# A change to a kernel

A Trainium2 kernel in raw Bass. Each change is traced through the code before it is run; then its result is given, and at the end why.

## The inputs

From the reference program:

~~~python
D_MODEL = 1024
BATCH = 1
SEQ = 1024
DEPTH = 2
GRID_W = 64
CTX_LEN = 256
N_EVEN = (DEPTH + 1) // 2
N_ODD = DEPTH // 2
EPS = 1e-6
ROPE_BASE = 10000.0
BLOCK = 128
F_GROUPS = 4
F_GROUP_DIM = 128
F_WIDTH = F_GROUPS * F_GROUP_DIM
MLA_HEADS = 8
MLA_NOPE = 64
MLA_ROPE = 32
MLA_V = 64
MLA_Q_RANK = 384
MLA_KV_RANK = 256
MLA_WIDTH = MLA_HEADS * MLA_V
MLA_SCALE = 1.0 / math.sqrt(MLA_NOPE + MLA_ROPE)
EVEN_SPLITS = (F_WIDTH, F_WIDTH, MLA_Q_RANK, MLA_KV_RANK, MLA_ROPE, MLA_WIDTH)
EVEN_IN = sum(EVEN_SPLITS)
KV_COL0 = 2 * F_WIDTH + MLA_Q_RANK
KV_COL1 = KV_COL0 + MLA_KV_RANK + MLA_ROPE
EVEN_OUT = F_WIDTH + MLA_WIDTH
GQA_HEADS = 16
GQA_KV_HEADS = 4
GQA_GROUP = GQA_HEADS // GQA_KV_HEADS
GQA_HEAD_DIM = 64
WINDOW = 128
GQA_Q = GQA_HEADS * GQA_HEAD_DIM
GQA_KV = GQA_KV_HEADS * GQA_HEAD_DIM
GQA_WIDTH = GQA_Q
GQA_SCALE = 1.0 / math.sqrt(GQA_HEAD_DIM)
ODD_SPLITS = (GQA_Q, GQA_KV, GQA_KV, GQA_WIDTH)
ODD_IN = sum(ODD_SPLITS)
N_EVEN_2 = (DEPTH + 1) // 2
def setup_inputs(seed=0):
    out = dict(first_inputs(seed))
    for name, value in second_inputs(seed + 1).items():
        if name != "x":
            out[name + "_2"] = value
    return out
def setup_inputs(seed=0):
    import zlib
    import numpy as np
    out = dict(_drawn_inputs(seed))
    spreads = {}
    factors = {'norm_g': 7.305,
     'e_q_norm': 8.0,
     'e_kv_norm': 8.0,
     'o_sink': 8.0,
     'lru_b_a_2': 64.0,
     'lru_b_x_2': 49.539}
    for name, (base, spread) in spreads.items():
        noise = np.random.default_rng([zlib.crc32(name.encode()), seed]).standard_normal(out[name].shape)
        drawn = base * np.exp(spread * noise) if base else spread * noise
        out[name] = __import__('jax').numpy.asarray(drawn.astype(out[name].dtype))
    for name, factor in factors.items():
        out[name] = (out[name] * factor).astype(out[name].dtype)
    return out
~~~

## The kernel

This version passes the check below. Parts that the changes do not touch are left out, as marked.

~~~python
from contextlib import ExitStack
import math
import numpy as np
import concourse.bass as bass
from concourse import mybir
F32 = mybir.dt.float32
F32R = mybir.dt.float32r
BF16 = mybir.dt.bfloat16
U32 = mybir.dt.uint32
ALU = mybir.AluOpType
ACT = mybir.ActivationFunctionType
AX_X = mybir.AxisListType.X
P = 128
D = 1024
KT = D // P
S = 1024
CTX = 256
NL, NCT = S // P, CTX // P
NT = NL + NCT
COLS = S + CTX
# ... lines 21 to 30 left out
SH, SD = 8, 64
S_SCALE = SD ** -0.5
HH = 4
LRU_AFTER = (2, 5, 8, 11)
LEVELS = 7
# ... lines 36 to 47 left out
NCB = 266
CS_WIN, CS_STRICT, NCS = 0, 256, 384
TAB = 1024
def shape_constants():
    f = np.float32
    i = np.arange(P)
    base, stage = np.zeros((P, NCB), f), np.zeros((P, NCS), f)
# ... lines 55 to 84 left out
    for m in range(LEVELS):
        size = P >> m
# ... lines 87 to 102 left out
        self.own, self.ins, self.sem = own, ins, None
    def then_inc(self, sem, n):
        self.ins.then_inc(sem, n)
        self.own.count[sem.name] = self.own.count.get(sem.name, 0) + n
        self.sem, self.at = sem, self.own.count[sem.name]
        return self
# ... lines 109 to 120 left out
def build(nc, A, out):
    with ExitStack() as ctx:
# ... lines 123 to 132 left out
        HT = sb("HT", [P, KT * COLS])
# ... lines 134 to 140 left out
        MOD = sb("MOD", [P, 2, 24, 2])
        ASC = sb("ASC", [P, 2, KT, 2])
# ... lines 143 to 150 left out
        def work(off, n):
            return WORK[:, off:off + n]
# ... lines 153 to 155 left out
        GB = [work(6144, 1024), work(7168, 1024)]
# ... lines 157 to 176 left out
        ev = {"act": sem("act_evicted"), "dve": sem("dve_evicted")}
        act_step = sem("act_step")
# ... lines 179 to 182 left out
        s_ready = sem("s_ready")
        p_ready = sem("p_ready")
        s_free = sem("s_free")
        dve_to_pe = sem("dve_to_pe")
# ... lines 187 to 199 left out
        decay_ready = sem("decay_ready")
        logs_ready = sem("logs_ready")
        units, by_index, n_by = {}, [], {"act": 0, "dve": 0}
        ring = {"size": BANKS, "next": 0}
        last_in_bank = [None] * BANKS
        def bank_is_free(pe, bank):
            if last_in_bank[bank] is not None:
                by, n = last_in_bank[bank]
                pe.wait_ge(ev[by], n)
# ... lines 209 to 212 left out
        def open_unit(pe, key, by):
            assert key not in units, key
            bank = ring["next"]
            ring["next"] = (bank + 1) % ring["size"]
            n_by[by] += 1
            bank_is_free(pe, bank)
            units[key] = (len(by_index), by, n_by[by], bank)
            by_index.append(key)
            last_in_bank[bank] = (by, n_by[by])
            return PS[:, bank * 512:(bank + 1) * 512]
# ... lines 223 to 226 left out
        def take(eng, key, by):
            assert units[key][1] == by, (key, by)
            return view(eng, key)
        def pe_read(eng, key):
            eng.wait_ge(unit_ready, units[key][0] + 1)
        def landed(eng, *keys):
            for key in keys:
                _, b, n, _ = units[key]
                eng.wait_ge(ev[b], n)
# ... lines 236 to 260 left out
        for name, c0 in (("g_gate0", 1536), ("g_gate1", 2048), ("g_kv", 1024), ("g_q0", 0), ("g_q1", 512)):
# ... lines 262 to 264 left out
        for name, c0 in (("r_gate", 1024), ("r_qk", 0), ("r_v", 512), ("s_gate", 3072), ("s_q", 1536),
                         ("s_k", 2048), ("s_v", 2560)):
# ... lines 267 to 269 left out
        for name, c0 in (("l_x", 2048), ("l_gate", 2560), ("h_gate", 1536), ("h_f", 512), ("h_q", 0), ("h_i", 1024)):
# ... lines 271 to 301 left out
        stick = Att("stick", [(t, h) for t in range(NL) for h in range(SH)],
                    len(mla.jobs) + len(gqa.jobs), 1024, 3, 3)
        def n_keys(att, t):
            if att is mla:
                return CTX if t < NCT else COLS
            if att is gqa:
                return CTX + P * (min(t + 2, NL) - max(t - 1, 0))
            return P * (t + 1)
        def score_at(att, j):
            o = att.bank0 * 512 + (j % att.bufs) * att.wide
            return PS[:, o:o + att.wide]
# ... lines 313 to 320 left out
        mla.P = [work(3840, 1280), work(5120, 1280)]
        mla.PT = [work(6400, 1280), work(15616, 1280)]
        mla.O = [work(16896, 512), work(17408, 512)]
        gqa.P = [work(11776, 640), work(12416, 640)]
        gqa.PT = [work(13056, 640), work(13696, 640)]
        gqa.O = [work(14336, 1024), work(15360, 1024)]
        stick.P = [HT[:, 2048:3072], HT[:, 3072:4096]]
        stick.PT = [HT[:, 4096:5120], HT[:, 5120:6144]]
        stick.O = [HT[:, 8192:8704], HT[:, 8704:9216]]
# ... lines 330 to 333 left out
        QN = work(12800, 768)
# ... lines 335 to 340 left out
        KT1 = HT[:, :].rearrange("p (h c) -> p h c", h=MH)
# ... lines 342 to 364 left out
        SQT = work(5888, 4096).rearrange("p (k c) -> p k c", k=4)
        SKT = work(9984, 4096).rearrange("p (k c) -> p k c", k=4)
        SV = work(14080, 4096).rearrange("p (t n) -> p t n", t=NL)
        SA = [HT[:, 0:1024], HT[:, 1024:2048]]
        SR, SSP = [HT[:, 6144:7168], HT[:, 9216:10240]], HT[:, 7168:8192]
        HQ = work(0, 4096).rearrange("p (t h c) -> p t h c", t=NL, h=HH)
        HB = work(4096, 4096).rearrange("p (t h c) -> p t h c", t=NL, h=HH)
        HV = work(8192, 4096).rearrange("p (t n) -> p t n", t=NL)
        LXW = S + CONV - 1
        LX = work(12288, LT * LXW).rearrange("p (k c) -> p k c", k=LT)
        XC = work(0, 4096).rearrange("p (k c) -> p k c", k=LT)
        LR = [work(8192, 1024), work(9216, 1024)]
        LTH, LM = work(10240, 1024), work(11264, 1024)
# ... lines 378 to 386 stand in the diff
        HON = HT[:, 9216:9728]
        HJ = HT[:, 9728:9856]
        NS = LEVELS + 2
        GW = TABL[:, :].rearrange("p (g c) -> p g c", g=8)
        def heads4(ap, n=4):
            return ap.rearrange("p (h c) -> p h c", h=n)
        block = ctx.enter_context(nc.Block())
        @block.tensor
        def _(pe):
            mm = nc.tensor.matmul
# ... lines 397 to 403 left out
            def project_t(key, w, f, c0, c1, by, k_rows=KT, src=None, m=P):
                bank = open_unit(pe, key, by)
# ... lines 406 to 410 left out
            def project_n(key, t, w, f0, f1, by, k_rows=KT, src=None):
                bank = open_unit(pe, key, by)
# ... lines 413 to 417 left out
            def transposes(key, ins_, by, m=P):
                bank = open_unit(pe, key, by)
# ... lines 420 to 427 left out
            bank = open_unit(pe, "vc", "dve")
# ... lines 429 to 500 left out
            def attention(att, q_ready, operands, values, prep):
                J = len(att.jobs)
                set_ring(pe, att.bank0)
                for j in range(att.steps):
                    if j < J:
                        t, h = att.jobs[j]
                        if h == 0:
                            q_ready(t)
                        if att is stick:
                            if j >= att.bufs:
                                pe.wait_ge(s_free, j - att.bufs + 1)
                        elif j >= att.bufs:
                            pe.wait_ge(p_ready, att.base + j - att.bufs + 1)
                        operands(j, t, h, score_at(att, j)).then_inc(s_ready, 1)
                        prep(t, h)
                    jj = j - att.lag - 2
                    if 0 <= jj < J:
                        t, h = att.jobs[jj]
                        n = n_keys(att, t) // P
                        for k in range((n + 3) // 4):
                            landed(pe, ("pt", att.name, jj, k))
                        bank = open_unit(pe, ("pv", att.name, jj), "dve")
                        for q in range(n):
                            last = mm(bank[:, 0:64], att.PT[jj % 2][:, q * P:(q + 1) * P], values(t, h, q),
                                      start=q == 0, stop=q == n - 1)
                        finish_unit(last)
                    jj = j - att.lag - 1
                    if 0 <= jj < J:
                        t, h = att.jobs[jj]
                        pe.wait_ge(p_ready, att.base + jj + 1)
                        n = n_keys(att, t) // P
                        for k, q in enumerate(range(0, n, 4)):
                            transposes(("pt", att.name, jj, k),
                                       [att.P[jj % 2][:, (q + r) * P:(q + r + 1) * P] for r in range(min(4, n - q))],
                                       "act" if k % 2 == 0 else "dve")
                    jj = j - att.lag - 3
                    if 0 <= jj < J and (jj == J - 1 or att.jobs[jj + 1][1] == 0):
                        t, _ = att.jobs[jj]
                        landed(pe, ("pv", att.name, jj))
                        o = att.O[t % 2]
                        for k in range(o.shape[1] // 512):
                            transposes(("ot", att.name, t, k), [o[:, (4 * k + r) * P:(4 * k + r + 1) * P] for r in range(4)], "dve")
                set_ring(pe, BANKS)
# ... lines 544 to 792 left out
            def stick_scores(j, t, h, sc):
# ... lines 794 to 798 left out
                mm(sc[:, c:c + P], q, SKT[r:r + 64, h // 2, c:c + P], start=True, stop=False)
                return mm(sc[:, c:c + P], ID_BF, STRICT_BF, start=False, stop=True)
            for name in ("s_q", "s_k"):
# ... lines 802 to 806 left out
            attention(stick, lambda t: None, stick_scores, lambda t, h, q: SV[:, q, h * SD:(h + 1) * SD],
                      lambda t, h: None)
            for t in range(NL):
                landed(pe, ("ot", "stick", t, 0))
            pe.sem_inc(layer_done, 1)
            boundary(3, "r_out")
            def lru_gates(ct):
                pe.wait_ge(gw_in, 16 * 16)
                pe.wait_ge(dve_to_pe, 4 + ct)
                for gate in range(2):
                    for half in range(2):
                        bank = open_unit(pe, ("lg", ct, gate, half), "act")
# ... lines 819 to 831 left out
            w = weights(pe, "h_i")
            for t in range(NL):
                project_n(("hv", t), t + NCT, w, 0, 512, "act" if t % 2 else "dve")
            pe.wait_ge(unit_ready, len(by_index))
            end_chunk("h_i")
            pe.sem_inc(layer_done, 1)
            def hg_level(t, m):
                if m == LEVELS:
                    if t == 0:
                        pe.wait_ge(dve_to_pe, 8)
# ... lines 842 to 850 stand in the diff
            def hg_out(t):
                pe.wait_ge(dve_to_pe, 8 + (t + 1) * (LEVELS + 1))
                transposes(("hkn", t), [HKD[:, h * P:(h + 1) * P] for h in range(HH)], "act")
                for m in range(LEVELS + 1):
                    landed(pe, ("hl", t, m))
                if t:
                    landed(pe, ("hkv", t - 1))
                bank = open_unit(pe, ("ho", t), "dve")
                for h in range(HH):
                    last = mm(bank[:, h * P:(h + 1) * P], HAT[t % 2][:, h * P:(h + 1) * P], HV[:, t, h * P:(h + 1) * P],
# ... lines 861 to 864 left out
            def hg_state(t):
                landed(pe, ("hkn", t))
                bank = open_unit(pe, ("hkv", t), "dve")
# ... lines 868 to 872 left out
            for t in range(NL + 1):
                after = {1: hg_out, 2: hg_state, 3: lambda t: (landed(pe, ("ho", t)), head_pairs_out("h", t, HON))}
                if t < NL:
                    hg_level(t, LEVELS)
                for m in range(LEVELS):
# ... lines 878 to 885 left out
        def _(act):
# ... lines 887 to 889 left out
            def link(ins):
                ins.then_inc(act_step, 1)
            def from_dve():
                got[0] += 1
                act.wait_ge(to_act, got[0])
            def give(ins):
                ins.then_inc(to_dve, 1)
# ... lines 897 to 923 left out
            def x_evict(b, i):
                c = slice(i * P, (i + 1) * P)
                bank = take(act, ("xt", b, i, 0), "act")
                for q in range(4):
                    if b < 2:
                        j = 0 if i >= NCT else 1
                        ins = f(HTv[:, q, c], bank[:, q * P:(q + 1) * P], ACT.Identity,
                                scale=ASC[:, b, q, j:j + 1], bias=MOD[:, b, q, j:j + 1])
# ... lines 932 to 934 left out
                ins.then_inc(ev["act"], 1)
            def y_rows(b, i):
                n = bound_at[b, i]
                for half in range(2):
                    bank = take(act, ("y", b, i, half), "act")
                    f(JUNK[:, 0:512], bank, ACT.Square, accum_out=SM[:, 4 + half:5 + half])
                    f(YB[n % 2][:, half * 512:(half + 1) * 512], bank, ACT.Copy).then_inc(ev["act"], 1)
                from_dve()
                give(f(SM[:, 7:8], SM[:, 6:7], ACT.Sqrt, scale=1.0 / D, bias=EPSC[:, :]))
            def boundary(b):
                tiles = [i for bb, i in bounds if bb == b]
                def high_parts(i):
                    c = slice(i * P, (i + 1) * P)
                    f(HTR[:, :, c], MIXT[:, :, c], ACT.Copy).then_inc(mix_high, 1)
                if b:
                    act.wait_ge(layer_done, closes[b])
                    high_parts(tiles[0])
                    for half in range(2):
                        w = weights(act, f"{out_chunks[b]}{half}")
                        for k in range(KT):
                            f(WHI[half][:, k, :], w[:, k, :], ACT.Copy).then_inc(w_high, 1)
# ... lines 956 to 970 left out
            def silu_gate(name, kt0, groups):
                for c0, c1 in groups:
                    for q in range(4):
                        bank = take(act, (name, q, c0), "act")
                        f(MIXT[:, kt0 + q, c0:c1], bank[:, 0:c1 - c0], ACT.Silu).then_inc(ev["act"], 1)
            def copy_unit(key, dst, n, rows=P):
                bank = take(act, key, "act")
                f(dst, bank[0:rows, 0:n] if len(dst.shape) == 2 else bank[0:rows, 0:n].rearrange("p (h c) -> p h c", h=dst.shape[1]),
                  ACT.Copy).then_inc(ev["act"], 1)
            def attention(att, logs, weigh, prep):
                J = len(att.jobs)
                for j in range(att.steps):
                    jj = j - att.lag
                    if 0 <= jj < J:
                        if jj >= 2:
                            pe_read(act, ("pt", att.name, jj - 2, (n_keys(att, att.jobs[jj - 2][0]) - 1) // 512))
                        weigh(jj)
                    if j < J:
                        prep(*att.jobs[j])
                    if logs and 0 <= j - 1 < J:
                        logs(j - 1)
                    jj = j - att.lag - 1
                    if 0 <= jj < J:
                        n = n_keys(att, att.jobs[jj][0])
                        for k, c in enumerate(range(0, n, 512)):
                            if k % 2 == 0:
                                m = min(512, n - c)
                                copy_unit(("pt", att.name, jj, k), att.PT[jj % 2][:, c:c + m], m)
# ... lines 999 to 1014 left out
            for n, (tag, ka) in enumerate([("l", k) for k in range(NL)] + [("c", k) for k in range(NCT)]):
# ... lines 1016 to 1018 left out
                for gp in range(2):
                    bank = take(act, ("fp", tag, ka, gp), "act")
                    f(FP[n % 2][:, 2 * gp:2 * gp + 2, :, :].rearrange("p g r c -> p (g r c)"), bank, ACT.Copy).then_inc(ev["act"], 1)
            for n in range(NT + 1):
# ... lines 1023 to 1027 left out
                if n:
# ... lines 1029 to 1031 left out
                    bank = take(act, ("kvt", t), "act")
                    f(KVAT[:, :, c], bank[:, 0:256].rearrange("p (k c) -> p k c", k=2), ACT.Copy)
                    f(KPT[64:96, c], bank[64:96, 256:384], ACT.Copy).then_inc(ev["act"], 1)
            for h in range(1, MH, 2):
                for c0, c1 in TG:
                    copy_unit(("kt", h, c0), KT1[0:64, h, c0:c1], c1 - c0, rows=64)
            for t in range(1, NT, 2):
                copy_unit(("vm", t), VM[:, t, :], 512)
            def mla_qt(t):
                for half in range(2):
                    copy_unit(("qt", t, half), QT1[t % 2][0:M_QK, 4 * half:4 * half + 4, :], 512, rows=M_QK)
            mla_qt(0)
            attention(mla, None, softmax(mla, M_SCALE), lambda t, h: mla_qt(t + 1) if t + 1 < NT and h == 4 else None)
# ... lines 1045 to 1048 left out
            for n in range(NT):
                copy_unit(("gkt", n), KT2[:, :, n * P:(n + 1) * P], 512)
            def gqa_qt(t):
                for half in range(2):
                    copy_unit(("gqt", t, half), QT2[t % 2][:, 4 * half:4 * half + 4, :], 512)
            gqa_qt(0)
            attention(gqa, None, softmax(gqa, G_SCALE), lambda t, h: gqa_qt(t + 1) if t + 1 < NL and h == 8 else None)
# ... lines 1056 to 1058 left out
            def head_rms(key, junk):
# ... lines 1060 to 1062 left out
                link(ins)
                give(f(SM[:, 36:40], SM[:, 32:36], ACT.Sqrt, scale=1.0 / P, bias=EPSC[:, :]))
            act.wait_ge(rt_zero, 1)
            for t in range(NL + 1):
                if t < NL:
                    copy_unit(("rv", t), VR[t % 2], 512)
                    bank = take(act, ("rt", t), "act")
                    f(RKT, bank[:, 256:512].rearrange("p (a c) -> p a c", a=2), ACT.Copy)
                    for r in range(2):
                        ins = f(RT[t % 2][64 * r:64 * r + 64, r::2, :],
                                bank[64 * r:64 * r + 64, 0:256].rearrange("p (a c) -> p a c", a=2), ACT.Copy)
                    ins.then_inc(ev["act"], 1)
# ... lines 1075 to 1092 stand in the diff
                act.wait_ge(s_free, j + 1)
                f(stick.P[j % 2][:, 0:n], SR[j % 2][:, 0:n], ACT.Exp).then_inc(p_ready, 1)
            nc.scalar.preload_act_table_set(EXP_AND_LN)
            attention(stick, stick_a, stick_b, lambda t, h: None)
            boundary(3)
            act.wait_ge(stream_out, 4)
            for c0, c1 in TGL:
                for q in (1, 3):
                    copy_unit(("l_x", q, c0), LX[:, q, c0 - CTX + 3:c1 - CTX + 3], 512)
            from_dve()
            nc.scalar.preload_act_table_set(EXP_AND_LN)
            f(SM[:, 44:48], SM[:, 40:44], ACT.Exp)
            f(SM[:, 44:48], SM[:, 44:48], ACT.Ln, bias=1.0)
            give(f(SM[:, 60:64], SM[:, 56:60], ACT.Exp))
            from_dve()
            give(f(SM[:, 72:76], SM[:, 68:72], ACT.Ln))
            def lru_gates(ct):
                if ct >= 2:
                    act.wait_ge(lru_done, ct - 1)
                for gate in range(2):
                    b0 = VB["b_a" if gate == 0 else "b_x"] + ct
                    for half in range(2):
                        bank = take(act, ("lg", ct, gate, half), "act")
                        dst = LR[ct % 2][:, half * 512:half * 512 + 512] if gate == 0 else LX[:, ct, half * 512:half * 512 + 512]
                        f(dst, bank, ACT.Sigmoid, bias=VC[:, b0:b0 + 1]).then_inc(ev["act"], 1)
                f(LTH, LR[ct % 2], ACT.Tanh, scale=SM[:, 52 + ct:53 + ct])
                give(f(LR[ct % 2], LR[ct % 2], ACT.Exp, scale=SM[:, 48 + ct:49 + ct]))
            for n, name in enumerate(("l_gate", "h_gate")):
                for g, (c0, c1) in enumerate(TGL):
                    for q in range(4):
                        u = 8 * n + 4 * g + q
                        bank = take(act, (name, q, c0), "act")
                        f(MIXT[:, 4 - 4 * n + q, c0:c1], bank[:, 0:c1 - c0], ACT.Silu).then_inc(ev["act"], 1)
                        if u in LRU_AFTER:
                            lru_gates(LRU_AFTER.index(u))
                        if u - 1 in LRU_AFTER:
                            from_dve()
                            give(f(LM, LM, ACT.Sqrt))
            def by_tiles(name, dst, q, g, c0):
                bank = take(act, (name, q, c0), "act")
                f(dst[:, 4 * g:4 * g + 4, q, :], bank.rearrange("p (t c) -> p t c", t=4), ACT.Copy).then_inc(ev["act"], 1)
# ... lines 1134 to 1138 left out
            for u in range(2 * NL):
                if u % 2:
                    if u < NL:
                        by_tiles("h_q", HQ, u % 4, u // 4, TGL[u // 4][0])
                    else:
                        copy_unit(("hv", u - NL), HV[:, u - NL, :], 512)
                h, r = divmod(u, 4)
                if r == 0:
                    from_dve()
                    f(HA, HA, ACT.Exp)
                    give(f(HL_, HA, ACT.Ln, bias=1.0))
                if r == 2:
                    from_dve()
                    give(f(HK[:, :, h, :], HTT, ACT.Exp, bias=SM[:, 72 + h:73 + h]))
            for t in range(NL + 1):
                for s in range(NS):
                    n = t * NS + s
# ... lines 1156 to 1161 stand in the diff
                        copy_unit(("hkn", t - 1), HKN, 512)
                        head_rms(("ho", t - 1), HJ)
            boundary(4)
        @block.vector
        def _(dve):
            class v:
                order = InOrder(dve, dve_step)
                memset = order.op(nc.vector.memset)
                tensor_copy = order.op(nc.vector.tensor_copy)
                tensor_tensor = order.op(nc.vector.tensor_tensor)
# ... lines 1172 to 1178 left out
            def link(ins):
                ins.then_inc(dve_step, 1)
# ... lines 1181 to 1183 left out
            def give(ins):
                ins.then_inc(to_act, 1)
            def tell_pe(ins):
                ins.then_inc(dve_to_pe, 1)
            dve.wait_ge(const_in, 48)
            link(v.memset(ONES[:, :], 1.0))
# ... lines 1190 to 1192 left out
            link(v.tensor_copy(STRICT_BF, STAGE[:, CS_STRICT:CS_STRICT + P]))
            bank = take(dve, "vc", "dve")
            v.tensor_copy(VC[:, 0:NVA], bank[:, 0:NVA])
            v.tensor_copy(VC[:, 128:128 + NVB], bank[:, 128:128 + NVB]).then_inc(ev["dve"], 1)
            dve.wait_ge(ev["dve"], 1)
            def modulation(l):
                for m in range(7):
                    if m < 6:
                        if m >= 2:
                            pe_read(dve, ("modt", l, m - 2))
                        bank = take(dve, ("mod", l, m), "dve")
                        v.tensor_copy(MROW[0:2, (m % 2) * 512:(m % 2) * 512 + 512], bank[0:2, :]).then_inc(ev["dve"], 1)
                    if m:
                        bank = take(dve, ("modt", l, m - 1), "dve")
                        b0 = VA["b_mod"] + 24 * l + 4 * (m - 1)
                        v.tensor_tensor(MOD[:, l, 4 * (m - 1):4 * m, :], bank[:, 0:8].rearrange("p (m j) -> p m j", j=2),
                                        VC[:, b0:b0 + 4].unsqueeze(2).to_broadcast([P, 4, 2]), ALU.add).then_inc(ev["dve"], 1)
# ... lines 1210 to 1213 left out
            def gate_rows(l, j):
                for n in range(2):
# ... lines 1216 to 1220 left out
                    v.tensor_copy(GB[j][:, n * 512:(n + 1) * 512], bank).then_inc(ev["dve"], 1)
# ... lines 1222 to 1231 left out
            def x_evict(b, i):
# ... lines 1233 to 1242 left out
                ins.then_inc(ev["dve"], 1)
            def boundary(b):
# ... lines 1245 to 1251 left out
                def low_parts(i):
                    c = slice(i * P, (i + 1) * P)
                    dve.wait_ge(mix_high, split_at[b, i] + 1)
                    v.tensor_tensor(MIXT_R[:, :, c], MIXT[:, :, c], HTR[:, :, c], ALU.subtract).then_inc(mix_low, 1)
                if b:
                    low_parts(tiles[0])
                    for half in range(2):
                        w = weights(dve, f"{out_chunks[b]}{half}")
                        for k in range(KT):
                            dve.wait_ge(w_high, 16 * (b - 1) + KT * half + k + 1)
                            v.tensor_tensor(low_slot(b, half)[:, k, :], w[:, k, :], WHI[half][:, k, :],
                                            ALU.subtract).then_inc(w_low, 1)
                    low_parts(tiles[1])
                for k, i in enumerate(tiles):
# ... lines 1266 to 1270 left out
                    if b in (1, 2):
                        g = GB[0 if i >= NCT else 1]
                        for half in range(2):
                            c = slice(half * 512, (half + 1) * 512)
                            bank = take(dve, ("y", b, i, half), "dve")
                            v.tensor_tensor(YB[n % 2][:, c], bank, g[:, c], ALU.mult).then_inc(ev["dve"], 1)
                        landed(dve, ("y", b, i, 1))
                        ins = v.tensor_tensor(x, x, YB[n % 2], ALU.add)
                        give(ins)
                        if b == 2:
                            from_act()
                            link(v.reciprocal(SM[:, 85:86], SM[:, 2 + n % 2:3 + n % 2]))
                            give(v.scalar_tensor_tensor(x, x, SM[:, 85:86], GB[1], ALU.mult, ALU.mult))
                    elif b > 2:
                        landed(dve, ("y", b, i, 1))
                        give(v.tensor_tensor(SM[:, 6:7], SM[:, 4:5], SM[:, 5:6], ALU.add))
                        from_act()
                        link(v.reciprocal(SM[:, 86:87], SM[:, 7:8]))
                        landed(dve, ("y", b, i, 1))
                        link(v.scalar_tensor_tensor(YB[n % 2], YB[n % 2], SM[:, 86:87], GB[b % 2], ALU.mult, ALU.mult))
                        ins = v.tensor_tensor(x, x, YB[n % 2], ALU.add)
                        if b < 4:
                            give(ins)
# ... lines 1294 to 1302 left out
            def copy_unit(key, dst, n, rows=P):
                bank = take(dve, key, "dve")
                v.tensor_copy(dst, bank[0:rows, 0:n]).then_inc(ev["dve"], 1)
            def rope(dst, src, c2, s2, tmp, heads, w):
                hf = w // 2
                cb = c2.unsqueeze(1).to_broadcast([P, heads, w])
                sb_ = s2.unsqueeze(1).to_broadcast([P, heads, w])
                v.tensor_tensor(dst, src, cb, ALU.mult)
                v.tensor_tensor(tmp[:, :, 0:hf], src[:, :, hf:w], sb_[:, :, 0:hf], ALU.mult)
                link(v.tensor_tensor(tmp[:, :, hf:w], src[:, :, 0:hf], sb_[:, :, hf:w], ALU.mult))
                return v.tensor_tensor(dst, dst, tmp, ALU.add)
            def attention(att, sums, stat, scale_pv, prep, mix0, col0):
                J = len(att.jobs)
                for j in range(att.steps):
# ... lines 1317 to 1323 stand in the diff
                        t, h = att.jobs[jj]
                        o = att.O[t % 2][:, h * 64:(h + 1) * 64]
                        if scale_pv:
                            c = 8 + 4 * (jj % 4)
                            dve.wait_ge(p_ready, att.base + jj + 1)
                            if att is gqa:
                                v.tensor_tensor(SM[:, c + 2:c + 3], SM[:, c + 2:c + 3], SM[:, c + 1:c + 2], ALU.add)
                            v.reciprocal(SM[:, c + 3:c + 4], SM[:, c + 2:c + 3])
                            bank = take(dve, ("pv", att.name, jj), "dve")
                            v.tensor_scalar(o, bank[:, 0:64], SM[:, c + 3:c + 4], None, ALU.mult).then_inc(ev["dve"], 1)
                        else:
                            bank = take(dve, ("pv", att.name, jj), "dve")
                            v.tensor_copy(o, bank[:, 0:64]).then_inc(ev["dve"], 1)
                    jj = j - att.lag - 1
                    if 0 <= jj < J:
                        n = n_keys(att, att.jobs[jj][0])
                        for k, c in enumerate(range(0, n, 512)):
                            if k % 2 == 1:
                                m = min(512, n - c)
                                copy_unit(("pt", att.name, jj, k), att.PT[jj % 2][:, c:c + m], m)
                    jj = j - att.lag - 3
                    if 0 <= jj < J and (jj == J - 1 or att.jobs[jj + 1][1] == 0):
                        t, _ = att.jobs[jj]
                        for k in range(att.O[0].shape[1] // 512):
                            into_mix(("ot", att.name, t, k), mix0 + 4 * k, col0 + t * P)
            def into_mix(key, kt0, c):
                bank = take(dve, key, "dve")
                m = MIXT[:, kt0:kt0 + 4, c:c + P]
                v.tensor_tensor(m, m, heads4(bank), ALU.mult).then_inc(ev["dve"], 1)
            def row_max(att, scale):
                def run(j):
                    t, h = att.jobs[j]
                    n = n_keys(att, t)
                    c = 8 + 4 * (j % 4)
                    dve.wait_ge(s_ready, att.base + j + 1)
                    link(v.tensor_reduce(SM[:, c + 3:c + 4], score_at(att, j)[:, 0:n], AX_X, ALU.max))
                    if att is gqa:
                        link(v.tensor_scalar(SM[:, c + 3:c + 4], SM[:, c + 3:c + 4], scale, SINK[:, h:h + 1], ALU.mult, ALU.max))
                        give(v.tensor_scalar(SM[:, c:c + 1], SM[:, c + 3:c + 4], -1.0, None, ALU.mult))
                    else:
                        give(v.tensor_scalar(SM[:, c:c + 1], SM[:, c + 3:c + 4], -scale, None, ALU.mult))
# ... lines 1365 to 1396 left out
            for tag, ka in [("l", k) for k in range(NL)] + [("c", k) for k in range(NCT)]:
# ... lines 1398 to 1402 left out
                tt(m, m, heads4(bank), ALU.mult).then_inc(ev["dve"], 1)
# ... lines 1404 to 1408 left out
            for t in range(NT):
# ... lines 1410 to 1414 left out
                v.tensor_scalar(QAN[t % 2], bank[:, 0:M_QR], SM[:, 88:89], None, ALU.mult).then_inc(ev["dve"], 1)
# ... lines 1416 to 1419 left out
                rope(KVN[t % 2][:, 320:352].unsqueeze(1), bank[:, 256:288].unsqueeze(1), C2[:, t], S2[:, t],
                     TMP1[:, 0:32].unsqueeze(1), 1, 32).then_inc(ev["dve"], 1)
# ... lines 1422 to 1437 left out
            def mla_q(t):
                for half in range(2):
                    bank = take(dve, ("qn", t, half), "dve")
                    src = heads4(bank[:, 0:384])
                    dst = heads4(QN[:, half * 384:(half + 1) * 384])
# ... lines 1443 to 1445 left out
                    rope(dst[:, :, M_NOPE:], src[:, :, M_NOPE:], C2[:, t], S2[:, t],
                         heads4(TMP1[:, 128 * half:128 * half + 128]), 4, M_ROPE).then_inc(ev["dve"], 1)
# ... lines 1448 to 1456 left out
            for t in range(NT):
# ... lines 1458 to 1467 left out
                v.tensor_copy(kn[:, :, 1, :], kn[:, :, 0, :]).then_inc(ev["dve"], 1)
            def gqa_q(t):
                for half in range(2):
                    bank = take(dve, ("gq", t, half), "dve")
                    if half == 0 and t:
                        pe_read(dve, ("gqt", t - 1, 1))
                    rope(heads4(QN2[:, half * 512:(half + 1) * 512], 8), heads4(bank, 8), C2[:, t], S2[:, t],
                         heads4(TMP2[:, half * 512:(half + 1) * 512], 8), 8, GD).then_inc(ev["dve"], 1)
            gqa_q(0)
            attention(gqa, None, row_max(gqa, G_SCALE), True,
                      lambda t, h: gqa_q(t + 1) if t + 1 < NL and h == 2 else None, 0, CTX)
# ... lines 1479 to 1486 left out
            def head_norm(key, dst):
                bank = take(dve, key, "dve")
                from_act()
                link(v.reciprocal(SM[:, 64:68], SM[:, 36:40]))
                return v.tensor_tensor(heads4(dst), heads4(bank), SM[:, 64:68].unsqueeze(2).to_broadcast([P, 4, P]), ALU.mult)
            for t in range(NL + 2):
                if t < NL:
                    bank = take(dve, ("rqk", t), "dve")
                    rn = RN[t % 2]
                    if t >= 2:
                        pe_read(dve, ("rk", t - 2))
                    link(rope(heads4(rn, 8), heads4(bank, 8), C2[:, t], S2[:, t], heads4(TMP3, 8), 8, RDK))
                    dec = BASE[:, CB_QD:CB_QD + 8].unsqueeze(2).to_broadcast([P, 8, RDK])
                    v.tensor_tensor(heads4(rn, 8), heads4(rn, 8), dec, ALU.mult).then_inc(ev["dve"], 1)
                if 1 <= t <= NL:
                    u = t - 1
                    bank = take(dve, ("rs", u), "dve")
                    v.tensor_tensor(heads4(RSC[u % 2]), heads4(bank),
                                    BASE[:, CB_CAUSAL:CB_CAUSAL + P].unsqueeze(1).to_broadcast([P, 4, P]), ALU.mult).then_inc(ev["dve"], 1)
                if 2 <= t:
                    into_mix(("rot", "r", t - 2), 0, CTX + (t - 2) * P)
                if 1 <= t <= NL:
                    u = t - 1
                    head_norm(("ro", u), ON).then_inc(ev["dve"], 1)
                    bank = take(dve, ("rk", u), "dve")
                    link(v.tensor_tensor(RST, RST, bank[:, 0:256].rearrange("p (a c) -> p a c", a=2), ALU.add))
# ... lines 1513 to 1539 stand in the diff
            lam = VC[:, VB["lam"]:VB["lam"] + 4]
            lbl = VC[:, VB["lb"]:VB["lb"] + 4]
            for ct in range(LT):
                v.memset(LX[:, ct, 0:CONV - 1], 0.0)
            for c0, c1 in TGL:
                for q in (0, 2):
                    copy_unit(("l_x", q, c0), LX[:, q, c0 - CTX + 3:c1 - CTX + 3], 512)
            v.scalar_tensor_tensor(SM[:, 40:44], lam, -1.0, lam, ALU.mult, ALU.min)
            give(v.tensor_tensor(SM[:, 56:60], lbl, lbl, ALU.subtract))
            from_act()
            v.scalar_tensor_tensor(SM[:, 40:44], lam, 0.0, SM[:, 44:48], ALU.min, ALU.subtract)
# ... lines 1551 to 1554 left out
            v.tensor_tensor(SM[:, 60:64], SM[:, 60:64], SM[:, 60:64], ALU.subtract)
            give(v.tensor_scalar(SM[:, 68:72], SM[:, 60:64], -1.0, 1.0, ALU.mult, ALU.add))
# ... lines 1557 to 1560 left out
            for ct in range(LT):
# ... lines 1562 to 1564 left out
                for q in range(1, CONV):
                    ins = v.scalar_tensor_tensor(XC[:, ct, :], LX[:, ct, q:q + S], cw[q], XC[:, ct, :], ALU.mult, ALU.add)
                tell_pe(ins)
            for ct in range(LT):
# ... lines 1569 to 1572 left out
                give(v.scalar_tensor_tensor(LM, LM, 1.0, LTH, ALU.add, ALU.mult))
# ... lines 1574 to 1578 left out
                m = MIXT[:, 4 + ct, CTX:]
# ... lines 1580 to 1582 left out
            def by_tiles(name, dst, q, g, c0):
                bank = take(dve, (name, q, c0), "dve")
                v.tensor_copy(dst[:, 4 * g:4 * g + 4, q, :], bank.rearrange("p (t c) -> p t c", t=4)).then_inc(ev["dve"], 1)
# ... lines 1586 to 1591 left out
            for u in range(2 * NL):
                if u % 2 == 0:
                    if u < NL:
                        by_tiles("h_q", HQ, u % 4, u // 4, TGL[u // 4][0])
                    else:
                        copy_unit(("hv", u - NL), HV[:, u - NL, :], 512)
                h, r = divmod(u, 4)
                x = HB[:, :, h, :]
                if r == 0:
                    give(v.scalar_tensor_tensor(HA, x, -1.0, x, ALU.mult, ALU.min))
                if r == 2:
                    from_act()
                    v.scalar_tensor_tensor(HA, x, 0.0, HL_, ALU.min, ALU.subtract)
                    give(v.tensor_tensor(HTT, HA, x, ALU.subtract))
# ... lines 1606 to 1611 left out
            for buf in HAT + HQK:
                v.memset(buf, 0.0)
            tell_pe(v.memset(HS, 0.0))
# ... lines 1615 to 1618 left out
            masks = TABL[:, :].bitcast(U32).rearrange("p (m c) -> p m c", m=LEVELS + 1)
            def mask_in(t, m):
                bank = take(dve, ("hl", t, m), "dve")
                v.copy_predicated(heads4(HAT[t % 2]), masks[:, m, :].unsqueeze(1).to_broadcast([P, HH, P]),
                                  heads4(bank)).then_inc(ev["dve"], 1)
            def decayed(t, s):
                d = HD[(t * NS + s) % HDN]
                dve.wait_ge(decay_ready, t * NS + s + 1)
                q, k = HQ[:, t, :, :], HK[:, t, :, :]
                if s < LEVELS:
# ... lines 1629 to 1642 stand in the diff
                else:
                    tell_pe(v.tensor_tensor(heads4(HKD), k, heads4(d), ALU.mult))
            def normed_out(t):
                head_norm(("ho", t), HON).then_inc(ev["dve"], 1)
            def new_state(t):
                bank = take(dve, ("hkv", t), "dve")
                for h in range(HH):
                    ins = v.scalar_tensor_tensor(HS[:, h, :], HS[:, h, :], SM[:, 76 + h:77 + h], bank[:, h * P:(h + 1) * P],
                                                 ALU.mult, ALU.add)
                ins.then_inc(ev["dve"], 1)
            for t in range(NL + 1):
                after = {1: normed_out, 2: new_state, 3: lambda t: into_mix(("rot", "h", t), 0, CTX + t * P)}
                if t < NL:
                    decayed(t, 0)
                    mask_in(t, LEVELS)
                    decayed(t, 1)
# ... lines 1659 to 1665 stand in the diff
            boundary(4)
        @block.gpsimd
        def _(pool):
            dma = pool.dma_start
            dma(BASE[:, :], A["t_base"]).then_inc(const_in, 16)
            dma(STAGE, A["t_stage"]).then_inc(const_in, 16)
            dma(SINK[:, :], A["o_sink"].broadcast_to([P, GH])).then_inc(const_in, 16)
            dma(TABL[:, :], A["t_tabs"][0]).then_inc(tab_in, 16)
            old = {0: None, 1: None, 2: X1, 3: X2, 4: X3}
            new = {1: X1, 2: X2, 3: X3, 4: out}
# ... lines 1676 to 1700 left out
            def log_decays():
# ... lines 1702 to 1705 left out
                for n in range(NL * NS):
                    t, s = divmod(n, NS)
                    d, b = HD[n % HDN], HB[:, t, :, :]
                    if n >= HDN:
                        pt, ps = divmod(n - HDN, NS)
                        pool.wait_ge(dve_to_pe, 8 + pt * (LEVELS + 1) + min(ps, LEVELS) + 1)
                    if s < LEVELS:
                        size = P >> s
                        hf = size // 2
                        bb = b.rearrange("p h (n c) -> p (h n) c", c=size)
                        dd = d.rearrange("p (n c) -> p n c", c=size)
# ... lines 1717 to 1724 left out
            for b in range(5):
# ... lines 1726 to 1730 left out
                if b >= 2:
                    dst, src = {2: (GB[1], A["final_g"].rearrange("(a n) -> a n", a=1)),
                                3: (GB[1], A["post_norm_w_2"][0:1, :]), 4: (GB[0], A["post_norm_w_2"][1:2, :])}[b]
                    dma(dst, src.broadcast_to([P, D])).then_inc(bcast_in, 16)
# ... lines 1735 to 1755 left out
        def _(sp):
            for n, (name, src) in enumerate(chunks):
                if n >= WS:
                    sp.wait_ge(w_used, n - WS + 1)
                sp.dma_start(slot_view(n), src).then_inc(w_in[n % WS], 16)
# ... lines 1761 to 1780 left out
~~~

## The check

Each version is built for the chip and then run in the instruction-level simulator with its race detector on. The run must end, and the outputs must be finite and agree with the reference within bounds. A version can fail by a data race, a semaphore race, a deadlock, NaN or inf, wrong values, a read of memory that it has not written, or a refusal by the build. The simulator fills memory that was never written with NaN and refuses most reads of bytes that still belong to an earlier tile.

## Change 1, to the kernel above

~~~diff
--- before.py
+++ after.py
@@ -378,9 +378,9 @@
         HK = work(12288, 4096).rearrange("p (t h c) -> p t h c", t=NL, h=HH)
         HA, HTT = MIXT[:, :, 0:P], MIXT[:, :, P:2 * P]
         HL_ = work(16400, 1024).rearrange("p (t c) -> p t c", t=NL)
-        HDN = 4
-        HD = [HT[:, 512 * n:512 * n + 512] for n in range(HDN)]
-        HQK = [HT[:, 2048 + 1024 * n:3072 + 1024 * n].rearrange("p (r c) -> p r c", r=2) for n in range(HDN)]
+        HD = [HT[:, 512 * n:512 * n + 512] for n in range(4)] + [work(16400 + 512 * n, 512) for n in range(3)]
+        HQK = [HT[:, 2048 + 1024 * n:3072 + 1024 * n].rearrange("p (r c) -> p r c", r=2) for n in range(4)]
+        HDN, HQN = len(HD), len(HQK)
         HAT = [HT[:, 6144:6656], HT[:, 6656:7168]]
         HQI, HKD, HKN = HT[:, 7168:7680], HT[:, 7680:8192], HT[:, 8192:8704]
         HS = HT[:, 8704:9216].rearrange("p (h c) -> p h c", h=HH)
@@ -842,9 +842,9 @@
                     k, q = HK[:, t], HQ[:, t]
                 else:
                     pe.wait_ge(dve_to_pe, 8 + t * (LEVELS + 1) + m + 1)
-                    buf = HQK[(t * LEVELS + m) % HDN]
+                    buf = HQK[(t * LEVELS + m) % HQN]
                     k, q = heads4(buf[:, 1, :]), heads4(buf[:, 0, :])
-                bank = open_unit(pe, ("hl", t, m), "dve")
+                bank = open_unit(pe, ("hl", t, m), "act" if m < 2 else "dve")
                 for h in range(HH):
                     last = mm(bank[:, h * P:(h + 1) * P], k[:, h, :], q[:, h, :], start=True, stop=True)
                 finish_unit(last)
@@ -1075,18 +1075,22 @@
                 if t:
                     head_rms(("ro", t - 1), TMP3B)
             silu_gate("s_gate", 4, TGL)
-            for name, dst in (("s_q", SQT), ("s_k", SKT)):
+            for name, dst, scale in (("s_q", SQT, S_SCALE), ("s_k", SKT, 1.0)):
                 for c0, c1 in TGL:
                     for q in (1, 3):
-                        copy_unit((name, q, c0), dst[:, q, c0 - CTX:c1 - CTX], 512)
+                        bank = take(act, (name, q, c0), "act")
+                        f(dst[:, q, c0 - CTX:c1 - CTX], bank, ACT.Copy, scale=scale).then_inc(ev["act"], 1)
             for t in range(1, NL, 2):
                 copy_unit(("sv", t), SV[:, t, :], 512)
             act.wait_ge(layer_done, 3)
             def stick_a(j):
                 n = n_keys(stick, stick.jobs[j][0])
                 a = SA[j % 2][:, 0:n]
-                from_dve()
-                link(f(a, a, ACT.Exp))
+                act.wait_ge(s_ready, stick.base + j + 1)
+                if j >= 2:
+                    act.wait_ge(s_free, j - 1)
+                f(a, score_at(stick, j)[:, 0:n], ACT.Abs)
+                f(a, a, ACT.Exp, scale=-1.0)
                 give(f(a, a, ACT.Ln, bias=1.0))
             def stick_b(j):
                 n = n_keys(stick, stick.jobs[j][0])
@@ -1156,6 +1160,18 @@
                     if t < NL:
                         act.wait_ge(diff_ready, n + 1)
                         f(HD[n % HDN], HD[n % HDN], ACT.Exp).then_inc(decay_ready, 1)
+                    if t < NL and s in (2, 4):
+                        m = s // 2 - 1
+                        size, hf = P >> m, P >> (m + 1)
+                        bank = take(act, ("hl", t, m), "act")
+                        if m == 0 and t >= 2:
+                            pe_read(act, ("ho", t - 2))
+                        if m == 0:
+                            act.wait_ge(ev["dve"], units["hl", t, LEVELS][2])
+                        for r in range(0, P, size):
+                            ins = f(heads4(HAT[t % 2])[r:r + hf, :, r + hf:r + size],
+                                    heads4(bank)[r:r + hf, :, r + hf:r + size], ACT.Copy)
+                        ins.then_inc(ev["act"], 1)
                     if t and s == 3:
                         if t >= 2:
                             pe_read(act, ("hkv", t - 2))
@@ -1317,7 +1333,8 @@
                     if sums and 0 <= j - 2 < J:
                         sums(j - 2)
                     if j < J:
-                        stat(j)
+                        if stat:
+                            stat(j)
                         prep(*att.jobs[j])
                     jj = j - att.lag - 2
                     if 0 <= jj < J:
@@ -1513,27 +1530,24 @@
                     for a in range(2):
                         ins = v.tensor_scalar(RST[:, a, :], RST[:, a, :], BASE[:, CB_GC + a:CB_GC + a + 1], None, ALU.mult)
                     ins.then_inc(ev["dve"], 1)
-            for name, dst in (("s_q", SQT), ("s_k", SKT)):
+            for name, dst, scale in (("s_q", SQT, S_SCALE), ("s_k", SKT, 1.0)):
                 for c0, c1 in TGL:
                     for q in (0, 2):
-                        copy_unit((name, q, c0), dst[:, q, c0 - CTX:c1 - CTX], 512)
+                        bank = take(dve, (name, q, c0), "dve")
+                        v.tensor_scalar(dst[:, q, c0 - CTX:c1 - CTX], bank, scale, None, ALU.mult).then_inc(ev["dve"], 1)
             for t in range(0, NL, 2):
                 copy_unit(("sv", t), SV[:, t, :], 512)
             dve.wait_ge(layer_done, 3)
-            def stick_a(j):
-                n = n_keys(stick, stick.jobs[j][0])
-                dve.wait_ge(s_ready, stick.base + j + 1)
-                give(v.tensor_scalar(SA[j % 2][:, 0:n], score_at(stick, j)[:, 0:n], S_SCALE, 40.0, ALU.mult, ALU.min))
             def stick_b(j):
                 n = n_keys(stick, stick.jobs[j][0])
                 z, sp, r = score_at(stick, j)[:, 0:n], SSP[:, 0:n], SR[j % 2][:, 0:n]
                 from_act()
-                link(v.scalar_tensor_tensor(sp, z, S_SCALE, SA[j % 2][:, 0:n], ALU.mult, ALU.max))
+                v.scalar_tensor_tensor(sp, z, 0.0, SA[j % 2][:, 0:n], ALU.max, ALU.add)
                 if j >= 2:
                     dve.wait_ge(p_ready, stick.base + j - 1)
                 link(v.tensor_tensor_scan(r[:, ::-1], sp[:, ::-1], sp[:, ::-1], 0.0, ALU.add, ALU.max))
-                v.scalar_tensor_tensor(r, z, S_SCALE, r, ALU.mult, ALU.subtract).then_inc(s_free, 1)
-            attention(stick, stick_b, stick_a, False, lambda t, h: None, 4, CTX)
+                v.tensor_tensor(r, z, r, ALU.subtract).then_inc(s_free, 1)
+            attention(stick, stick_b, None, False, lambda t, h: None, 4, CTX)
             dve.wait_ge(layer_done, 4)
             boundary(3)
             dve.wait_ge(stream_out, 4)
@@ -1629,14 +1643,14 @@
                     n = t * LEVELS + s
                     size = P >> s
                     hf = size // 2
-                    if n >= HDN:
-                        pe_read(dve, ("hl",) + divmod(n - HDN, LEVELS))
+                    if n >= HQN:
+                        pe_read(dve, ("hl",) + divmod(n - HQN, LEVELS))
                     cut = lambda ap: ap.rearrange("p (n c) -> p n c", c=size)
                     dd = cut(d)
                     qq = q.rearrange("p h (n c) -> p (h n) c", c=size)
                     kk = k.rearrange("p h (n c) -> p (h n) c", c=size)
-                    v.tensor_tensor(cut(HQK[n % HDN][:, 0, :])[:, :, hf:size], qq[:, :, hf:size], dd[:, :, hf:size], ALU.mult)
-                    tell_pe(v.tensor_tensor(cut(HQK[n % HDN][:, 1, :])[:, :, 0:hf], kk[:, :, 0:hf], dd[:, :, 0:hf], ALU.mult))
+                    v.tensor_tensor(cut(HQK[n % HQN][:, 0, :])[:, :, hf:size], qq[:, :, hf:size], dd[:, :, hf:size], ALU.mult)
+                    tell_pe(v.tensor_tensor(cut(HQK[n % HQN][:, 1, :])[:, :, 0:hf], kk[:, :, 0:hf], dd[:, :, 0:hf], ALU.mult))
                 elif s == LEVELS:
                     v.tensor_tensor(heads4(HQI), q, heads4(d), ALU.mult)
                     v.tensor_copy(SM[:, 76:80].unsqueeze(2), heads4(d)[:, :, P - 1:P])
@@ -1659,7 +1673,8 @@
                 for m in range(LEVELS):
                     if t < NL:
                         decayed(t, m + 2)
-                        mask_in(t, m)
+                        if m >= 2:
+                            mask_in(t, m)
                     if t and m in after:
                         after[m](t - 1)
             dve.wait_ge(layer_done, 6)
~~~

### Trace

1. Hunks in order.
 - `HD` grows from 4 to 7 buffers, three of them at `work(16400 + 512 * n, 512)`. `HQK` stays at 4, under `HQN`.
 - PE: `HQK` is indexed by `HQN`, and units `("hl", t, 0)` and `("hl", t, 1)` belong to "act".
 - ACT: `s_q` is scaled at eviction. `stick_a` reads scores in PSUM itself (Abs, Exp, Ln).
 - ACT: at `s` = 2 and 4 it copies blocks of hl 0 and hl 1 into `HAT[t % 2]`.
 - DVE attention: `stat` may be None.
 - DVE: `s_q` is scaled, its `stick_a` is removed, and `stick_b` is rewritten.
 - DVE: `HQN` replaces `HDN` in `decayed`, and `mask_in` is skipped for m < 2.

2. Do the new `HD` buffers hit something live? They cover 16400 to 17936. `LX` ends at 12288 + 4*1027 = 16396, `HK` at 16384, and `SV` shows that `WORK` reaches at least 18176. `HL_` covers 16400 to 17424, so `HD[4]` and `HD[5]` lie on it. DVE last reads `HL_` at u = 14 (`HL_, ALU.min, ALU.subtract`). Pool writes `HD[4]` with no wait inside the loop, since n = 4 is below 7. Pool also reads `HB`, which is complete only after that point, but its opening waits (1702-1705) and the end of the `HB` computation (1606-1611) are left out. Nothing printed shows a fault.

3. Reuse with seven buffers: at n = 7, `divmod(0, 9)` gives (0, 0) and a wait for 8 + 1, the tick of `decayed(0, 0)`. At n = 14, n - 7 = 7 gives min(7, 7) + 1 = 8, reached only by the `HKD` tick at s = 8, later than the readers at s = 7. At n = 16, (1, 0) gives 8 + 8 + 1. Each consumer is covered. `HQK` on PE and DVE both use `% HQN`, with `pe_read` of unit n - 4.

4. Stick scores. The old formula was max(scale*z, ln(1 + exp(min(scale*z, 40)))). The new one is max(z, 0) + ln(1 + exp(-|z|)), the same softplus, with the scale moved into `SQT` on both evicting engines. The mask term, added by the second matmul, is no longer multiplied by 0.125. A large negative value gives Abs large, Exp 0, Ln 0 and max 0, and the later Exp gives 0. That is finite. The ScalarE skill page lists abs as filler in every table set, so the preloaded set serves.

5. Stick ordering. ACT waits `s_ready` for j and, for j = 2, `s_free` >= 1, which `stick_b(0)` raises after reading `SA[0]`. At j = 63 it waits for 62, from `stick_b(61)`. `give` after Ln then releases DVE, so the two engines do not read that score bank together. The removed `from_dve` matches the removed `give`. `stick_a(k)` needs `stick_b(k-2)`, which needs `p_ready` from ACT's weigh(k-4), issued earlier. No cycle. The removed `link` on `sp` sits under an `InOrder` wrapper, and unlinked dependent pairs are common there (`rope` output into later ops); its body is left out.

6. Legality of the ACT block copies. For m = 0 there is r = 0, rows 0:64, columns 64:128 of each head. For m = 1 there are r = 0 (rows 0:32, columns 32:64) and r = 64 (rows 64:96, columns 96:128). Start partitions are 0 and 64, with PSUM source and SBUF target, allowed for ScalarE. These are exactly the level blocks that the masks would select.

7. Does the "act" eviction count still match? By the DVE order of the passing code, PE appears to open hl(t,0), hl(t,1), then hkn(t-1); PE lines 878-885 are left out. ACT evicts hl(t,0) at s = 2, hkn(t-1) at s = 3, and hl(t,1) at s = 4. So the count naming hl(t,1) is met by hkn. Could `landed(pe, ("hl", t, 1))` pass early? In tile t PE first runs `hg_state(t-1)`, whose `landed(pe, ("hkn", t))` needs the next count, reached only when hl(t,1) is copied. `hg_out(t)` comes in tile t+1, and bank reuse comes eight units later. The swap costs time but is covered.

8. Deadlock in tile 1. ACT at s = 2 needs hl(1,0) and DVE's eviction of hl(1,7). DVE reaches that after `decayed(1, 0)`, which needs only the s = 0 Exp. ACT at s = 3 needs hkn(0) and ho(0), which PE makes after hl(1,1); that in turn needs `decayed(1, 1)`. DVE's `normed_out(0)` waits for ACT at s = 3. ACT at s = 4 needs nothing from `hkv(0)`. No cycle.

9. Who writes `HAT[t % 2]`, and in what order? DVE's `copy_predicated(heads4(HAT[t % 2]), masks..., heads4(bank))` takes the whole [128, 4, 128] tile as its output. ACT writes inside that tile. First order: ACT waits `ev["dve"]` for hl(t, LEVELS) before hl(t,0), so the diagonal copy precedes both ACT copies. The later direction remains: ACT's copies against DVE's `mask_in(t, 2)`.

10. t = 0, DVE: `decayed(0,0)`, `mask_in(0,7)`, `decayed(0,1)`, `decayed(0,2)`, `decayed(0,3)`, `decayed(0,4)`, `mask_in(0,2)`. `decayed(0,4)` waits `decay_ready` >= 5. ACT raises that with the Exp of s = 4, and only afterwards issues the hl(0,1) copies. The hl(0,0) copies at s = 2 are before that Exp on a strict FIFO queue, so they are covered. The hl(0,1) copies are not.

11. Can another wait close it? `mask_in(0,2)` waits for PE's hl(0,2). PE needs `dve_to_pe` for `decayed(0,2)` and a free bank, last used well before hl(0,1). Neither needs ACT's hl(0,1) eviction. On ACT the copy waits for unit hl(0,1); the extra waits on other engines stand under `m == 0`. `mask_in(0,3)` is safe, since `decayed(0,5)` waits for the s = 5 Exp behind the copies.

12. A middle tile, t = 4: `normed_out(3)` has a `from_act` fed by `head_rms` at s = 3, still before hl(4,1) at s = 4. `decayed(4,4)` waits for 41, the s = 4 Exp. `new_state(3)`, which would be ordered through hkn, follows `mask_in(4,2)`. The gap repeats at t = 7. So ACT's writes to rows 0:32 and 64:96 and DVE's predicated write over the whole tile have no order in any tile.

13. Do the masks make it harmless? The elements selected at level 2 differ from those of level 1, so values may come out right. The access patterns still overlap, and the Trainium skill does not say that a predicated write touches only selected bytes. The added wait for hl(t, LEVELS), whose diagonal is also disjoint from level 0, guards exactly this kind of overlap in one direction.

14. Weighing: scores, counts, buffers and waits elsewhere hold on the printed lines, with the `HL_` overlap resting on unseen waits. The unordered pair in `HAT`, ACT's hl(t,1) copy against DVE's `mask_in(t, 2)`, exists on every schedule. The forecast is that the race detector reports a data race there; a pass would require the detector to honour the predicate.

Verdict before the run: it fails with a data race (chance of passing: 25 in 100).

### Result

The version failed with a data race.

~~~text
RaceCondition: Single-core race (core 0)
WRITE(HT) without proper synchronization with prior op WRITE(HT) which is Activation instruction #1671, but this WRITE is only synchronized with Activation instructions through #1670.
Prior Instruction I-17480 : ACT Activation wait:S[decay_ready]>=5 out=[dt.float32@HT_set+6176:[[10240, 32], [128, 4], [1, 32]]] in=[dt.float32@PS_set+1056:[[4096, 32], [128, 4], [1, 32]], 0, 1, 0] func=ActivationFunctionType.Copy  update:S[act_step]++1
Current Instruction I-25041 : DVE CopyPredicated wait:S[dve_to_pe]>=13 out=[dt.float32@HT_set+6144:[[10240, 128], [1, 512]]] in=[dt.uint32@TABL_set+256:[[1024, 128], [0, 4], [1, 128]], dt.float32@PS_set+1536:[[4096, 128], [1, 512]]]  update:S[dve_evicted]++1
~~~

## Trying a fix

Step 10 found it: I-17480 is the m = 1, r = 0 copy (6176 = 6144 + 32), after decay_ready reaches 5; I-25041 is `mask_in(0, 2)`. Both copies must precede the s = 4 Exp. Moving to s = 3 also restores the act_evicted order of step 7.

~~~diff
--- before.py
+++ after.py
@@ -1161,6 +1161,6 @@
                         act.wait_ge(diff_ready, n + 1)
                         f(HD[n % HDN], HD[n % HDN], ACT.Exp).then_inc(decay_ready, 1)
-                    if t < NL and s in (2, 4):
-                        m = s // 2 - 1
+                    if t < NL and s in (2, 3):
+                        m = s - 2
                         size, hf = P >> m, P >> (m + 1)
                         bank = take(act, ("hl", t, m), "act")
~~~

Both hl(t,1) copies now precede the Exp that `decayed(t, 4)` awaits, so `mask_in(t, 2)` is ordered behind them. Hl(t,1) needs only `decayed(t, 1)`, and hkn(t-1) is likely opened after it, so no wait cycle appears and eviction counts follow PE order. Risk remains in the `HD` overlap with `HL_`, whose Pool waits are left out, and in later numerical comparison. Passing is likely. Chance of passing: 84 in 100.

The patched version passed the check.

The run confirms that the move alone orders the pair; no chip ran it. It cures the fault and keeps the change whole; on ACT the s = 4 Exp, and in tiles 1 to 7 also the hkn(t-1) copy and `head_rms`, now stand behind the hl(t,1) copies. "must precede" is too strong: a DVE wait would also serve. "needs only" leaves out `bank_is_free`. "restores the act_evicted order" guesses at left-out PE lines 878-885.

## Why change 1 failed

A write must be ordered behind another engine's prior write to the same bytes, judged by the full access pattern, whatever a predicate selects; the message shows the check applying this. Before the change DVE alone wrote `HAT`, through one ordered stream.

Chip: unclear. The predicates should select disjoint elements, but the mask lines are left out, and the treatment of unselected bytes by a predicated write is not settled here.

The trace in hindsight. Steps 9 to 11 decided it, and they hold. Step 5's example is not borne out by the printed lines: the one printed `rope` output that a later DVE operation reads stands under `link(rope(...))`, while an unlinked dependent pair that is printed is `v.reciprocal(SM[:, c + 3:c + 4], ...)` into the `v.tensor_scalar` after it. Step 8's "needs only the s = 0 Exp" leaves out that `decayed(1, 0)`, with n = 7, also waits through `pe_read` for hl(0, 3).

The result settles step 14's doubt about the detector: it does not honour the predicate. Steps 6 and 13 on what the masks select, steps 7 and 8 on the order in which PE opens units, step 2 on `HL_` and step 5 on `InOrder` rested on left-out lines. If PE opens its units as step 7 infers, the patched version drops the swapped eviction order, which that step called covered.

To carry over. When part of a tile's writes moves from one engine to another, check that each moved write is ordered, directly or through a chain of waits, against every earlier and later access by another engine whose full access pattern overlaps it, predicated writes included, and check whether the signal relied on is issued before or after the moved write.
